# A change to a kernel

A Trainium2 kernel in raw Bass. Each change is traced through the code before it is run; then its result is given, and at the end why.

## The inputs

From the reference program:

~~~python
D_MODEL = 1024
BATCH = 1
SEQ = 512
DEPTH = 2
CHUNK = 64
N_MIXERS = 2
N_SSD_LAYERS = (DEPTH + 1) // 2
N_SWA_LAYERS = DEPTH // 2
EPS = 1e-6
D_FF = 4 * D_MODEL
SSD_HEAD_DIM = 64
SSD_INNER = (3 * D_MODEL) // 2
SSD_HEADS = SSD_INNER // SSD_HEAD_DIM
SSD_GROUPS = 4
SSD_STATE = 128
SSD_CONV = 4
SSD_GN = SSD_GROUPS * SSD_STATE
SSD_CONV_DIM = SSD_INNER + 2 * SSD_GN
SSD_IN = SSD_INNER + SSD_CONV_DIM + SSD_HEADS
SWA_HEAD_DIM = 64
SWA_Q_HEADS = D_MODEL // SWA_HEAD_DIM
SWA_KV_HEADS = 4
SWA_WINDOW = 128
SWA_WINDOW_CHUNKS = SWA_WINDOW // CHUNK
SWA_Q_WIDTH = SWA_Q_HEADS * SWA_HEAD_DIM
SWA_KV_WIDTH = SWA_KV_HEADS * SWA_HEAD_DIM
SWA_IN = SWA_Q_WIDTH + 2 * SWA_KV_WIDTH
MEM_TOKENS = 256
MEM_HEADS = 4
MEM_HEAD_DIM = 128
MEM_WIDTH = MEM_HEADS * MEM_HEAD_DIM
REL_BUCKETS = 32
REL_MAX_DIST = 128
kernel_name = "hybrid_ssd_swa_sink_memxattn_trunk"
~~~

The reference program's inputs, by name, type and shape:

~~~text
x: float32 [1, 512, 1024]
mem: float32 [1, 256, 1024]
ssd_w_in: float32 [1, 1024, 4632]
ssd_conv_w: float32 [1, 4, 2560]
ssd_conv_b: float32 [1, 2560]
ssd_dt_bias: float32 [1, 24]
ssd_A_log: float32 [1, 24]
ssd_D: float32 [1, 24]
ssd_gate_norm: float32 [1, 1536]
ssd_w_out: float32 [1, 2048, 1024]
swa_w_in: float32 [1, 1024, 2048]
swa_sinks: float32 [1, 16]
swa_w_out: float32 [1, 1536, 1024]
rel_bias: float32 [32, 16]
mem_norm: float32 [2, 1024]
w_mem_kv: float32 [2, 1024, 1024]
norm_mix_pre: float32 [2, 1024]
norm_mix_post: float32 [2, 1024]
norm_mlp_pre: float32 [2, 1024]
norm_mlp_post: float32 [2, 1024]
w_up: float32 [2, 1024, 4096]
w_down: float32 [2, 4096, 1024]
~~~

## The kernel

This version passes the check below. Parts that the changes do not touch are left out, as marked.

~~~python
import math
from contextlib import ExitStack
import numpy as np
import concourse.bass as bass
from concourse import mybir
F32 = mybir.dt.float32
F32R = mybir.dt.float32r
ALU = mybir.AluOpType
ACT = mybir.ActivationFunctionType
AX = mybir.AxisListType
P = 128
T, D, FF, M = 512, 1024, 4096, 256
KT, NT, MT = D // P, T // P, M // P
EPS = 1e-6
HD, SH, SG, SR = 64, 24, 4, 6
SI = SH * HD
XBC = SI + 2 * SG * P
TAPS = 4
C_DT, C_QM0 = SI + XBC, SI + XBC + SH
QH, KVH, CH = 16, 4, 64
NCH = T // CH
MH = 4
NBUCKET, REL = 32, 192
LOOK = 3
B_MEM, N_MEM = 0, 0
B_Q0, N_Q0 = 4, 4
B_Z, N_Z, G_Z = 5, 5, 3
B_X, N_X, G_X = 8, 8, 5
B_W0, N_W0 = 13, 13
B_F0, N_F0 = 17, 15
B_KV, N_KV = 33, 27
B_QA, N_QA = 34, 28
B_Q1, N_Q1 = 35, 29
B_QB, N_QB = 36, 30
B_W1, N_W1 = 37, 31
B_F1, N_F1 = 40, 33
N_PANELS = 4 * (B_F1 + 16)
ARENA = 211968
POOL = 83456
# ... lines 40 to 42 left out
def bucket_onehot():
    rel = np.arange(-127, 65)
    n = np.abs(rel)
    f = np.float32
    large = 8 + (np.log(np.maximum(n, 1).astype(f) / f(8)) / f(math.log(16)) * f(8)).astype(np.int32)
    bucket = np.where(rel > 0, 16, 0) + np.where(n < 8, n, np.minimum(large, 15))
    return (np.arange(NBUCKET)[:, None] == bucket[None, :]).astype(f)
def build(nc, a, out):
    ctx = ExitStack()
    with ctx:
        def sem(name):
            return ctx.enter_context(nc.semaphore(name))
        base = (nc.sbuf_base + 31) // 32 * 32
        ctx.enter_context(nc.sbuf_tensor("arena", [P, ARENA // 4], F32))
        pool = base + POOL
        at = [base]
        def put(name, shape, dt=F32, off=None):
            size = int(np.prod(shape[1:])) * 4
            where = at[0] if off is None else pool + int(off * 1024)
            assert where + size <= base + ARENA, name
            if off is None:
                at[0] += (size + 31) // 32 * 32
            return nc.alloc_sbuf_tensor_at(name, shape, dt, offset=where)
# ... lines 66 to 74 left out
        after = put("after", [P, P])
# ... lines 76 to 103 left out
        sz_t = sz[:, :, :, :].rearrange("p t a n -> p t (a n)")
        xbcT = put("xbcT", [P, G_X, 4, T], F32, 24)
        xbc_t = xbcT[:, :, :, :].rearrange("p j b t -> p (j b) t")
        qmT0 = put("qmT0", [P, MH, T], F32, 24)
        mp0 = [put(f"mp0{i}", [P, 2, M], F32, 32 + 2 * i) for i in range(2)]
# ... lines 109 to 111 left out
        xpad = [put(f"xpad{i}", [P, TAPS - 1 + T], F32, 84 + 2.03125 * i) for i in range(2)]
        conv = [put(f"conv{i}", [P, T], F32, 88.0625 + 2 * i) for i in range(2)]
        tanh = [put(f"tanh{i}", [P, T], F32, 80 + 2 * i) for i in range(2)]
        dtw = put("dtw", [P, KT, SH], F32, 85)
        dthi = put("dthi", [P, KT, SH], F32R, 86)
# ... lines 117 to 137 left out
        hidhi = put("hidhi", [P, 4, 4, T], F32R, 24)
        hidlo = put("hidlo", [P, 4, 4, T], F32R, 56)
        kT = put("kT", [CH, KVH, T], F32, 0)
        V = put("V", [P, NT, KVH * CH], F32, 8)
        V2 = put("V2", [P, NT, KVH * CH], F32, 12)
        qmT1 = put("qmT1", [P, MH, T], F32, 16)
        y1hi = put("y1hi", [P, 8, T], F32R, 24)
        y1lo = put("y1lo", [P, 8, T], F32R, 40)
        qT = put("qT", [CH, QH // 2, NCH, 2, CH], F32, 56)
        mp1 = [put(f"mp1{i}", [P, 2, M], F32, 108 + 2 * i) for i in range(2)]
        ymhi1 = put("ymhi1", [P, MH, T], F32R, 92)
        ymlo1 = put("ymlo1", [P, MH, T], F32R, 100)
        pT = [nc.alloc_sbuf_tensor_at(f"pT{i}", [P, 4, 2, CH], F32, offset=kv_at + 8192 + 2048 * i)
              for i in range(2)]
        mpT1 = [put(f"mpT1{i}", [P, MT, T], F32, 116 + 4 * i) for i in range(2)]
        bias = nc.alloc_sbuf_tensor_at("bias", [P, 8, P], F32, offset=kv_at)
        satt = nc.alloc_sbuf_tensor_at("satt", [P, 6, 64], F32, offset=small_at)
        sc = [nc.alloc_sbuf_tensor_at("sc0", [P, 4, P], F32, offset=small_at + 2048),
              put("sc1", [P, 4, P], F32, 90)]
        o_tok = put("o_tok", [P, NT, D], F32, 24)
        g_mem, g_mix_pre, g_mix_post, g_mlp_pre, g_mlp_post = (
            [par[:, 16 * j + 8 * i:16 * j + 8 * i + 8] for i in range(2)] for j in range(5))
        g_gate = par[:, 80:92]
        conv_w = par[:, 92:172].rearrange("p (w j b) -> p w j b", w=TAPS, b=4)
        conv_b = par[:, 172:192].rearrange("p (j b) -> p j b", b=4)
        G = [ctx.enter_context(nc.psum_tensor(f"G{i}", [P, 512], F32)) for i in range(4)]
        X = [ctx.enter_context(nc.psum_tensor(f"X{i}", [P, 512], F32)) for i in range(4)]
        Ybank, Obank, Sbank = [X[2], G[1]], [X[3], G[2]], G[0]
        raw_in = [sem(f"raw_in{i}") for i in range(2)]
        hi_done, lo_done = sem("hi_done"), sem("lo_done")
        panel_done = sem("panel_done")
        out_ready = sem("out_ready")
        bank_free = [sem(f"bank_free{i}") for i in range(4)]
        mem_in, x_in, par_in, dtw_in, bc_in = (
            sem(n) for n in ("mem_in", "x_in", "par_in", "dtw_in", "bc_in"))
        rel_in, sink_in, bias_in = sem("rel_in"), sem("sink_in"), sem("bias_in")
        consts = sem("consts")
        dve_step, pool_step = sem("dve_step"), sem("pool_step")
        eps_done = sem("eps_done")
        par_tr, par_done = sem("par_tr"), sem("par_done")
        rel_mm, rel_sb, rel_out = sem("rel_mm"), sem("rel_sb"), sem("rel_out")
        tr_ready = sem("tr_ready")
        h_ready = sem("h_ready")
        sq_ready, sq_used = sem("sq_ready"), sem("sq_used")
        hsq_ready, hsq_added = sem("hsq_ready"), sem("hsq_added")
        cmean_ready, croot_ready, diag_ready, rrow_ready = (
            sem(n) for n in ("cmean_ready", "croot_ready", "diag_ready", "rrow_ready"))
        rstd_ready = sem("rstd_ready")
        root_ready = sem("root_ready")
        u_ready, uhi_ready, ulo_ready = sem("u_ready"), sem("uhi_ready"), sem("ulo_ready")
        psq_ready, psq_added = sem("psq_ready"), sem("psq_added")
        xbc_step = sem("xbc_step")
        z_tanh, conv_step, conv_ready, x_tanh, xbc_done = (
            sem(n) for n in ("z_tanh", "conv_step", "conv_ready", "x_tanh", "xbc_done"))
        dthi_done, dtlo_done, dt_mm, dt_copied, dt_tr = (
            sem(n) for n in ("dthi_done", "dtlo_done", "dt_mm", "dt_copied", "dt_tr"))
        dt_act, dt_dve = sem("dt_act"), sem("dt_dve")
        cs_mm, cs_exp = sem("cs_mm"), sem("cs_exp")
        s_tr, s_xread, s_bread, s_cb, s_cbm = (
            sem(n) for n in ("s_tr", "s_xread", "s_bread", "s_cb", "s_cbm"))
        s_in, s_seg, s_exp, s_m = sem("s_in"), sem("s_seg"), sem("s_exp"), sem("s_m")
        s_xdec, s_st, s_state, s_decayed = (
            sem(n) for n in ("s_xdec", "s_st", "s_state", "s_decayed"))
        s_off, s_y, s_yread, s_gated, s_gsq = (
            sem(n) for n in ("s_off", "s_y", "s_yread", "s_gated", "s_gsq"))
        gate_root, gate_done = sem("gate_root"), sem("gate_done")
        y_tr, y_hi, y_lo = sem("y_tr"), sem("y_hi"), sem("y_lo")
        ma_s, ma_neg, ma_exp, ma_p, ma_tr, ma_pT, ma_o, ma_hi, ma_lo = (
            sem(n) for n in ("ma_s", "ma_neg", "ma_exp", "ma_p", "ma_tr", "ma_pT", "ma_o", "ma_hi", "ma_lo"))
        hidsq_done, hhi_done, hid_done = sem("hidsq_done"), sem("hhi_done"), sem("hid_done")
        v2_done = sem("v2_done")
        a_s, a_sb, a_neg, a_exp, a_p, a_tr, a_pT, a_o, a_hi, a_lo = (
            sem(n) for n in ("a_s", "a_sb", "a_neg", "a_exp", "a_p", "a_tr", "a_pT", "a_o", "a_hi", "a_lo"))
        o_tr, o_sent = sem("o_tr"), sem("o_sent")
        o_copied = [sem(f"o_copied{i}") for i in range(2)]
        skew = nc.dram_tensor("bias_rows", (QH, CH * REL), F32, kind="Internal").ap()
        def group_ready(eng, n, p_end, b):
            if b < 3:
                eng.wait_ge(out_ready, 3 * n + b + 1)
            else:
                eng.wait_ge(panel_done, p_end)
        block = ctx.enter_context(nc.Block())
        @block.sync
        def _(sp):
            def load(src, blk, q):
                if not (isinstance(blk, int) and 4 * blk + q < 2):
                    sp.wait_ge(lo_done, 4 * blk + q - 1)
                sp.dma_start(raw[q % 2][:, :, :], src).then_inc(raw_in[q % 2], 16)
            def view(w, c0, groups):
                return w[:, c0:c0 + 512 * groups].rearrange("(q k p) (j n) -> q j p k n", k=2, p=P, n=512)
            sp.dma_start(mem_tok[:, :, :], a["mem"][0].rearrange("(t p) d -> p t d", p=P)).then_inc(mem_in, 16)
            v = [view(a["w_mem_kv"][i], 0, 2) for i in range(2)]
            for q in range(2):
                load(v[0][q, 0], B_MEM, q)
            sp.dma_start(x_tok[:, :, :], a["x"][0].rearrange("(t p) d -> p t d", p=P)).then_inc(x_in, 16)
            for n in range(4):
                for q in range(4):
                    if 4 * n + q >= 2:
                        load(v[n // 2][q, n % 2], B_MEM + n, q)
            v = view(a["ssd_w_in"][0], C_QM0, 1)
            for q in range(4):
                load(v[q, 0], B_Q0, q)
            v = view(a["ssd_w_in"][0], 0, G_Z)
            with sp.Fori(0, G_Z) as j:
                for q in range(4):
                    load(v[q, j], B_Z + j, q)
            v = view(a["ssd_w_in"][0], SI, G_X)
            with sp.Fori(0, G_X) as j:
                for q in range(4):
                    load(v[q, j], B_X + j, q)
            v = view(a["ssd_w_out"][0], 0, 2)
            with sp.Fori(0, 2) as j:
                for q in range(8):
                    load(v[q, j], B_W0 + 2 * j + q // 4, q % 4)
            def mlp(i, blk):
                up = view(a["w_up"][i], 0, 8)
                down = a["w_down"][i].rearrange("(f q k p) (j n) -> f q j p k n", f=2, q=8, k=2, n=512)
                for f in range(2):
                    with sp.Fori(0, 4) as j:
                        for q in range(4):
                            load(up[q, 4 * f + j], blk + 8 * f + j, q)
                    with sp.Fori(0, 2) as j:
                        for q in range(8):
                            load(down[f, q, j], blk + 8 * f + 4 + 2 * j + q // 4, q % 4)
            mlp(0, B_F0)
            v = view(a["swa_w_in"][0], QH * CH, 1)
            for q in range(4):
                load(v[q, 0], B_KV, q)
            for blk, c0 in ((B_QA, 0), (B_Q1, (QH + 2 * KVH) * CH), (B_QB, 512)):
                v = view(a["swa_w_in"][0], c0, 1)
                for q in range(4):
                    load(v[q, 0], blk, q)
            v = view(a["swa_w_out"][0], 0, 2)
            for n in range(12):
                load(v[n % 6, n // 6], B_W1 + n // 4, n % 4)
            mlp(1, B_F1)
            o = out[0].rearrange("(t p) d -> p t d", p=P)
            for x in range(KT // 2):
                cols = slice(2 * P * x, 2 * P * x + 2 * P)
                for half in range(2):
                    sp.wait_ge(o_copied[half], x + 1)
                sp.dma_start(o[:, :, cols], o_tok[:, :, cols]).then_inc(o_sent, 16)
            sp.wait_ge(o_sent, 16 * (KT // 2))
        @block.gpsimd
        def _(ps):
            ps.memset(ident[:, :], 0.0).then_inc(pool_step, 1)
            ps.memset(upper[:, :], 1.0).then_inc(pool_step, 1)
            ps.memset(after[:, :], 1.0).then_inc(pool_step, 1)
            ps.wait_ge(pool_step, 3)
            ps.affine_select(out=ident[:, :], in_=ident[:, :], compare_op=ALU.not_equal, fill=1.0,
                             base=0, pattern=[[-1, P]], channel_multiplier=1).then_inc(consts, 1)
            ps.memset(mean[:, :], 1.0 / D).then_inc(consts, 1)
            ps.affine_select(out=upper[:, :], in_=upper[:, :], compare_op=ALU.is_ge, fill=0.0,
                             base=0, pattern=[[1, P]], channel_multiplier=-1).then_inc(consts, 1)
            ps.affine_select(out=after[:, :], in_=after[:, :], compare_op=ALU.is_gt, fill=0.0,
                             base=0, pattern=[[-1, P]], channel_multiplier=1).then_inc(consts, 1)
            ps.memset(ones[:, :], 1.0).then_inc(consts, 1)
            ps.wait_ge(rel_out, 16)
            with ps.Fori(0, G_X) as j:
                for b in range(4):
                    ps.wait_ge(x_tanh, 4 * j + b + 1)
                    ps.tensor_tensor(xbcT[:, j, b, :], tanh[b % 2][:, :], conv[b % 2][:, :],
                                     ALU.mult).then_inc(xbc_step, 1)
                    ps.wait_ge(xbc_step, 4 * j + b + 1)
                    ps.tensor_tensor(xbcT[:, j, b, :], xbcT[:, j, b, :], conv[b % 2][:, :],
                                     ALU.add).then_inc(xbc_done, 1)
            ps.wait_ge(consts, 5)
            ps.wait_ge(dt_dve, 12)
            ps.wait_ge(cs_exp, 1)
            dA, aft, tot = (small[:, r, :].rearrange("p (t h) -> p t h", t=NT) for r in (R_DA, R_AFT, R_TOT))
            def decay(u):
                c, g = divmod(u, SG)
                gh = slice(SR * g, SR * g + SR)
                ps.wait_ge(s_state, u - SG + 1)
                ps.wait_ge(s_off, u - SG + 1)
                ps.tensor_tensor(state[:, gh, :], state[:, gh, :],
                                 tot[:, c, gh].unsqueeze(2).to_broadcast([P, SR, HD]),
                                 ALU.mult).then_inc(s_decayed, 1)
            for c in range(NT):
                for g in range(SG):
                    u = SG * c + g
                    for r in range(2):
                        h0 = SR * g + 3 * r
                        if u >= 1:
                            ps.wait_ge(s_seg, 2 * u + r - 1)
                        ps.tensor_tensor(seg_in[r][:, :, :], upper[:, :].unsqueeze(1).to_broadcast([P, 3, P]),
                                         dA[:, c, h0:h0 + 3].unsqueeze(2).to_broadcast([P, 3, P]),
                                         ALU.mult).then_inc(s_in, 1)
                    if SG < u <= SG * (NT - 1):
                        decay(u - 1)
                    if c == NT - 1:
                        continue
                    gh = slice(SR * g, SR * g + SR)
                    ps.wait_ge(s_xread, 6 * (c + 1))
                    if u >= 2:
                        ps.wait_ge(s_st, u - 1)
                    ps.tensor_tensor(Xdec[u % 2][:, :, :], Xdt[:, gh, :],
                                     aft[:, c, gh].unsqueeze(2).to_broadcast([P, SR, HD]),
                                     ALU.mult).then_inc(s_xdec, 1)
            def add_squares(m):
                for k in range(1, KT):
                    ps.wait_ge(hsq_ready, 8 * (m - 2) + k + 1)
                    if k >= 2:
                        ps.wait_ge(hsq_added, 7 * (m - 2) + k - 1)
                    ps.tensor_tensor(sqsum[:, :], sqsum[:, :], sq[k % 2][:, :], ALU.add).then_inc(hsq_added, 1)
            add_squares(2)
            add_squares(3)
            for b in (2, 3):
                ps.wait_ge(bank_free[b], N_KV + 1)
            ps.tensor_copy(V2[0:CH, :, :], V[0:CH, :, :]).then_inc(v2_done, 1)
            ps.tensor_copy(V2[CH:P, 1:NT, :], V[CH:P, 0:NT - 1, :]).then_inc(v2_done, 1)
            add_squares(4)
        @block.scalar
        def _(act):
            rows = (("mem_norm", 0, 16), ("norm_mix_pre", 16, 16), ("norm_mix_post", 32, 16),
                    ("norm_mlp_pre", 48, 16), ("norm_mlp_post", 64, 16), ("ssd_gate_norm", 80, 12))
            for name, r0, n in rows:
# ... lines 355 to 367 left out
            def hi(blk, q):
                if isinstance(blk, int) and 4 * blk + q >= N_PANELS:
                    return
                act.wait_ge(raw_in[q % 2], 32 * blk + 16 * (q // 2) + 16)
                if not (isinstance(blk, int) and blk == 0):
                    act.wait_ge(panel_done, 4 * blk + q - 3)
                act.activation(whi[q][:, :, :], raw[q % 2][:, :, :], ACT.Copy).then_inc(hi_done, 1)
            def ahead(blk, qs=range(4)):
                for q in qs:
                    hi(blk + (q + LOOK) // 4, (q + LOOK) % 4)
            def squares(m, src, bufs):
                cols = src.shape[2]
                for k in range(KT):
                    act.wait_ge(h_ready, 8 * m + k + 1)
                    if k >= 2:
                        act.wait_ge(sq_used, S0[m] + k - 1)
                    act.activation(bufs[k % 2][:, 0:cols], src[:, k, :], ACT.Square).then_inc(sq_ready, 1)
            def root(m, dst):
                act.wait_ge(sq_used, S0[m] + KT)
                act.activation(dst, X[0][:, 0:dst.shape[1]], ACT.Sqrt, bias=eps[:, 0:1]).then_inc(root_ready, 1)
            def u_hi(c0, dst, bufs):
                for k in range(KT):
                    act.wait_ge(u_ready, c0 + k + 1)
                    act.activation(dst[:, k, :], bufs[k % 2][:, 0:dst.shape[2]], ACT.Copy).then_inc(uhi_ready, 1)
            def root_column(n):
                act.wait_ge(cmean_ready, n + 1)
                act.activation(rcol[:, 0, :], X[0][:, 0:NT], ACT.Sqrt, bias=eps[:, 0:1]).then_inc(croot_ready, 1)
            def root_row(m):
                root_column(2 * m - 3)
                act.wait_ge(rrow_ready, 2 * m - 2)
                act.activation(rstd[:, :], X[1][:, :], ACT.Copy).then_inc(rstd_ready, 1)
            def pre_norm(m, gain):
                for k in range(KT):
                    act.wait_ge(h_ready, 8 * m + k + 1)
                    act.activation(uhi[:, k, :], hT[:, k, :], ACT.Copy, scale=gain[:, k:k + 1]).then_inc(uhi_ready, 1)
                    if k == 0:
                        act.wait_ge(cmean_ready, 2 * m - 3)
                        dst = sqsum
                    else:
                        if k >= 3:
                            act.wait_ge(hsq_added, 7 * (m - 2) + k - 2)
                        dst = sq[k % 2]
                    act.activation(dst[:, :], hT[:, k, :], ACT.Square).then_inc(hsq_ready, 1)
            def mem_copy(i, j):
                n = 2 * i + j
                for b in range(4):
                    group_ready(act, N_MEM + n, 4 * (B_MEM + n) + 4, b)
                    dst = memKT[i][:, b, :] if j == 0 else memV[i][:, b // 2, M * (b % 2):M * (b % 2) + M]
                    act.activation(dst, G[b][:, 0:M], ACT.Copy).then_inc(bank_free[b], 1)
# ... lines 417 to 422 left out
            act.dma_start(skew.rearrange("h (q r) -> h q r", r=REL),
                          rel_t[:, :].unsqueeze(1).to_broadcast([QH, CH, REL])).then_inc(rel_out, 16)
            squares(0, memT, sq0)
            hi(0, 2)
# ... lines 427 to 442 left out
            def memory_exp(i, mp, B, n):
                act.wait_ge(ma_neg, 8 * i + n + 1)
                if n >= 2:
                    act.wait_ge(ma_tr, 8 * i + n - 1)
                for t in range(2):
                    j = 2 * n + t
                    act.activation(mp[n % 2][:, t, :], B[n % 2][:, M * t:M * t + M], ACT.Exp,
                                   bias=msum[:, 1, j:j + 1], accum_out=msum[:, 2, j:j + 1]).then_inc(ma_exp, 1)
            def memory_step(i, mp, mpT, yh, B, n):
                h, tp = divmod(n, 2)
                act.wait_ge(ma_tr, 8 * i + n + 1)
                act.activation(mpT[h % 2][:, :, 256 * tp:256 * tp + 256],
                               B[2][:, :].rearrange("p (m n) -> p m n", m=MT), ACT.Copy).then_inc(ma_pT, 1)
                if n + 1 < 2 * MH:
                    memory_exp(i, mp, B, n + 1)
                if tp == 0 and h >= 1:
                    memory_out(i, yh, B, h - 1)
            def memory_out(i, yh, B, h):
                act.wait_ge(ma_o, 4 * i + h + 1)
                act.activation(yh[:, h, :], B[3][:, :], ACT.Copy).then_inc(ma_hi, 1)
# ... lines 463 to 466 left out
            for j in range(G_Z):
# ... lines 468 to 485 left out
                for b in range(4):
                    group_ready(act, N_Z + j, 4 * (B_Z + j) + 4, b)
                    if b >= 2 or j >= 1:
                        act.wait_ge(bank_free[(b + 2) % 4], N_Z + j + b // 2)
                    act.activation(tanh[b % 2][:, :], G[b][:, :], ACT.Tanh, scale=0.5).then_inc(z_tanh, 1)
            with act.Fori(0, G_X) as j:
                ahead(B_X + j)
                def x_copy(b):
                    group_ready(act, N_X + j, 4 * (B_X + j) + 4, b)
                    act.activation(xpad[b % 2][:, TAPS - 1:], G[b][:, :], ACT.Copy)
                    act.wait_ge(xbc_done, 4 * j + b + 1)
                    act.activation(conv[b % 2][:, :], G[b][:, :], ACT.Identity, scale=conv_w[:, TAPS - 1, j, b:b + 1],
                                   bias=conv_b[:, j, b:b + 1]).then_inc(bank_free[b], 1)
                def x_tanh_of(b):
                    act.wait_ge(conv_ready, 4 * j + b + 1)
                    act.activation(tanh[b % 2][:, :], conv[b % 2][:, :], ACT.Tanh).then_inc(x_tanh, 1)
                x_copy(0)
                x_copy(1)
# ... lines 504 to 511 left out
            def gate_square(u):
                c, g = divmod(u, SG)
                act.wait_ge(s_gated, u + 1)
                act.activation(ysq[:, :], sz_t[:, c, 384 * g:384 * g + 384], ACT.Square,
                               accum_out=gsum[:, 0, u:u + 1]).then_inc(s_gsq, 1)
# ... lines 517 to 538 left out
            act.activation(gsum[:, 1, :], gsum[:, 0, :], ACT.Sqrt, bias=eps[:, 0:1],
                           scale=SG / SI).then_inc(gate_root, 1)
            act.wait_ge(rel_out, 16)
            rowsv = skew[:, CH - 1:CH - 1 + CH * (REL - 1)].rearrange("(r s) (q n) -> s q r n", s=2, n=REL - 1)
            for s in range(2):
# ... lines 544 to 547 left out
            def post_square(m, k, buf, src):
                if k >= 2:
                    act.wait_ge(psq_added, 8 * m + k - 1)
                act.activation(buf, src, ACT.Square).then_inc(psq_ready, 1)
            def out_proj(n0, blk, pan, m):
                act.activation(eps[:, 4:5], eps[:, 0:1], ACT.Sqrt)
                for j in range(2):
                    for q in range(pan):
                        x = pan * j + q
                        ahead(blk + x // 4, (x % 4,))
                    for b in range(4):
                        group_ready(act, n0 + j, 4 * blk + pan * (j + 1), b)
                        act.activation(outT[:, j, b, :], G[b][:, :], ACT.Copy).then_inc(bank_free[b], 1)
                        act.wait_ge(bank_free[b], n0 + j + 1)
                        post_square(m, 4 * j + b, sq[b % 2][:, :], outT[:, j, b, :])
            def mlp(i, n0, blk):
# ... lines 564 to 570 left out
                    def square(b):
                        act.wait_ge(bank_free[b], n0 + 6 * f + j + 1)
                        act.activation(sq[b % 2][:, :], ub[b % 2][:, :], ACT.Square).then_inc(hidsq_done, 1)
                    def hid_hi(b):
                        act.wait_ge(hidsq_done, c + b + 1)
                        act.activation(hidhi[:, j, b, :], sq[b % 2][:, :], ACT.Copy).then_inc(hhi_done, 1)
# ... lines 577 to 584 left out
                for f in range(2):
                    with act.Fori(1 - f, 4) as j:
                        up(f, j)
                    for j in range(2):
# ... lines 589 to 615 left out
            def w_exp(u):
                w = P if u % NCH else CH
                act.wait_ge(a_neg, u + 1)
                act.activation(satt[:, 2, 4 * u:4 * u + 4], satt[:, 4, 4 * u:4 * u + 4], ACT.Exp).then_inc(a_exp, 1)
                for r in range(4):
                    act.activation(sc[u % 2][:, r, 0:w], sc[u % 2][:, r, 0:w], ACT.Exp,
                                   bias=satt[:, 1, 4 * u + r:4 * u + r + 1],
                                   accum_out=satt[:, 3, 4 * u + r:4 * u + r + 1]).then_inc(a_exp, 1)
            def w_out(u):
                hf, c = divmod(u, NCH)
                act.wait_ge(a_o, u + 1)
                act.activation(y1hi[:, 4 * hf:4 * hf + 4, CH * c:CH * c + CH],
                               X[3][:, 0:256].rearrange("p (r q) -> p r q", r=4), ACT.Copy).then_inc(a_hi, 1)
            def w_step(u):
                w = P if u % NCH else CH
                act.wait_ge(a_tr, u + 1)
                act.activation(pT[u % 2][0:w, :, :, :],
                               X[2][0:w, :].rearrange("p (r s q) -> p r s q", r=4, s=2), ACT.Copy).then_inc(a_pT, 1)
                if u + 1 < 2 * NCH:
                    w_exp(u + 1)
                if u >= 1:
                    w_out(u - 1)
# ... lines 638 to 662 left out
        def _(dve):
            steps = [0]
            def link(ins):
                steps[0] += 1
                ins.then_inc(dve_step, 1)
                dve.wait_ge(dve_step, steps[0])
            def lo(blk, q):
                if isinstance(blk, int) and 4 * blk + q >= N_PANELS:
                    return
                dve.wait_ge(hi_done, 4 * blk + q + 1)
                dve.tensor_tensor(wlo[q][:, :, :], raw[q % 2][:, :, :], whi[q][:, :, :].bitcast(F32),
                                  ALU.subtract).then_inc(lo_done, 1)
            def ahead(blk, qs=range(4)):
                for q in qs:
                    lo(blk + (q + LOOK) // 4, (q + LOOK) % 4)
            def u_tiles(c0, src, gain, rt, bufs, hi_t, lo_t):
                def u_lo(k):
                    dve.wait_ge(uhi_ready, c0 + k + 1)
                    dve.tensor_tensor(lo_t[:, k, :], bufs[k % 2][:, 0:cols], hi_t[:, k, :].bitcast(F32),
                                      ALU.subtract).then_inc(ulo_ready, 1)
# ... lines 683 to 691 left out
            def post_add(m, k):
                dve.wait_ge(psq_ready, 8 * m + k + 1)
                if k == 0:
                    dve.tensor_copy(sqsum[:, :], sq[0][:, :]).then_inc(psq_added, 1)
                else:
                    dve.wait_ge(psq_added, 8 * m + k)
                    dve.tensor_tensor(sqsum[:, :], sqsum[:, :], sq[k % 2][:, :], ALU.add).then_inc(psq_added, 1)
            def root_diagonal(n):
                dve.wait_ge(croot_ready, n + 1)
                link(dve.reciprocal(rcol[:, 1, :], rcol[:, 0, :]))
                dve.tensor_tensor(ub[1][:, :].rearrange("p (t n) -> p t n", t=NT),
                                  ident[:, :].unsqueeze(1).to_broadcast([P, NT, P]),
                                  rcol[:, 1, :].unsqueeze(2).to_broadcast([P, NT, P]), ALU.mult).then_inc(diag_ready, 1)
            def post_norm(m, gain, gain_pre=None, blk=None):
                def u_lo(k):
                    dve.wait_ge(uhi_ready, U0[m + 2] + k + 1)
                    dve.scalar_tensor_tensor(out=ulo[:, k, :], in0=hT[:, k, :], scalar=gain_pre[:, k:k + 1],
                                             in1=uhi[:, k, :].bitcast(F32), op0=ALU.mult,
                                             op1=ALU.subtract).then_inc(ulo_ready, 1)
# ... lines 711 to 714 left out
                for k in range(KT):
# ... lines 716 to 720 left out
                    dve.wait_ge(dve_step, steps[0])
                    dve.tensor_tensor(hT[:, k, :], hT[:, k, :], ub[k % 2][:, :], ALU.add).then_inc(h_ready, 1)
                if gain_pre is not None:
                    u_lo(KT - 1)
            def pre_root(m):
                dve.wait_ge(h_ready, 8 * m + 8)
                root_diagonal(2 * m - 3)
# ... lines 728 to 755 left out
            def dt_link(ins):
                n_dt[0] += 1
                ins.then_inc(dt_dve, 1)
                dve.wait_ge(dt_dve, n_dt[0])
            def row(r):
                return small[:, r, :]
            def by_tile(r):
                return small[:, r, :].rearrange("p (t h) -> p t h", t=NT)
            def head_row(v, n=NT):
                return v.unsqueeze(1).to_broadcast([P, n, SH])
            def softplus():
                dve.wait_ge(dt_tr, 1)
                dve.wait_ge(bc_in, 48)
                dt_link(dve.tensor_tensor(by_tile(R_RAW), X[1][:, 0:NT * SH].rearrange("p (t h) -> p t h", t=NT),
                                          head_row(bcast[:, 0, :]), ALU.add))
                dt_link(dve.scalar_tensor_tensor(out=row(R_ABS), in0=row(R_RAW), scalar=-1.0, in1=row(R_RAW),
                                                 op0=ALU.mult, op1=ALU.max))
                dve.wait_ge(dt_act, 2)
                dt_link(dve.tensor_scalar(row(R_1E), row(R_E), 1.0, None, ALU.add))
                dt_link(dve.tensor_scalar(row(R_E1), row(R_1E), 1.0, None, ALU.subtract))
                dt_link(dve.scalar_tensor_tensor(out=row(R_T), in0=row(R_E1), scalar=0.0, in1=row(R_E),
                                                 op0=ALU.is_equal, op1=ALU.mult))
                dt_link(dve.tensor_scalar(row(R_E1), row(R_E1), 1e-30, None, ALU.max))
                dt_link(dve.reciprocal(row(R_Q), row(R_E1)))
                dt_link(dve.tensor_tensor(row(R_Q), row(R_Q), row(R_E), ALU.mult))
                dve.wait_ge(dt_act, 3)
                dt_link(dve.tensor_tensor(row(R_Q), row(R_Q), row(R_LN), ALU.mult))
                dt_link(dve.tensor_tensor(row(R_Q), row(R_Q), row(R_T), ALU.add))
                dt_link(dve.scalar_tensor_tensor(out=row(R_DT), in0=row(R_RAW), scalar=0.0, in1=row(R_Q),
                                                 op0=ALU.max, op1=ALU.add))
                dt_link(dve.scalar_tensor_tensor(out=by_tile(R_DA), in0=by_tile(R_DT), scalar=-1.0,
                                                 in1=head_row(small[:, R_A, 0:SH]), op0=ALU.mult, op1=ALU.mult))
            def maxima(i, B, n):
                j = 2 * n
                dve.wait_ge(ma_s, 8 * i + n + 1)
                link(dve.tensor_reduce(msum[:, 0, j:j + 2], B[n % 2][:, :].rearrange("p (t n) -> p t n", t=2),
                                       AX.X, ALU.max))
                dve.tensor_scalar(msum[:, 1, j:j + 2], msum[:, 0, j:j + 2], -1.0, None, ALU.mult).then_inc(ma_neg, 1)
            def memory_lo(i, yh, yl, B, h):
                dve.wait_ge(ma_hi, 4 * i + h + 1)
                dve.tensor_tensor(yl[:, h, :], B[3][:, :], yh[:, h, :].bitcast(F32), ALU.subtract).then_inc(ma_lo, 1)
            def memory_step(i, mp, yh, yl, B, n):
                h, tp = divmod(n, 2)
                j = 2 * n
                dve.wait_ge(ma_exp, 16 * i + 2 * n + 2)
                link(dve.reciprocal(msum[:, 3, j:j + 2], msum[:, 2, j:j + 2]))
                dve.tensor_tensor(mp[tp][:, :, :], mp[tp][:, :, :],
                                  msum[:, 3, j:j + 2].unsqueeze(2).to_broadcast([P, 2, M]), ALU.mult).then_inc(ma_p, 1)
                if n + 1 < 2 * MH:
                    maxima(i, B, n + 1)
                if tp == 0 and h >= 1:
                    memory_lo(i, yh, yl, B, h - 1)
            ahead(B_Q0)
            for j in range(G_Z):
                for q in range(4):
                    ahead(B_Z + j, (q,))
                    n = 4 * j + q - 2
                    if n == -2:
                        softplus()
                    elif n == -1:
                        maxima(0, X, 0)
                    elif n < 2 * MH:
                        memory_step(0, mp0, ymhi0, ymlo0, X, n)
                    elif n == 2 * MH:
                        memory_lo(0, ymhi0, ymlo0, X, MH - 1)
                for b in range(4):
                    dve.wait_ge(z_tanh, 4 * j + b + 1)
                    dve.scalar_tensor_tensor(out=sz[:, b, j, :], in0=tanh[b % 2][:, :], scalar=1.0,
                                             in1=G[b][:, :], op0=ALU.add, op1=ALU.mult).then_inc(bank_free[b], 1)
            for i in range(2):
                dve.memset(xpad[i][:, 0:TAPS - 1], 0.0).then_inc(xbc_done, 1)
            dve.wait_ge(xbc_done, 2)
            with dve.Fori(0, G_X) as j:
                ahead(B_X + j)
                for b in range(4):
                    dve.wait_ge(bank_free[b], N_X + j + 1)
                    c, x = conv[b % 2][:, :], xpad[b % 2]
                    for n, w in enumerate((2, 1, 0)):
                        if n > 0:
                            dve.wait_ge(conv_step, 8 * j + 2 * b + n)
                        dve.scalar_tensor_tensor(out=c, in0=x[:, w:w + T], scalar=conv_w[:, w, j, b:b + 1], in1=c,
                                                 op0=ALU.mult, op1=ALU.add).then_inc(conv_ready if w == 0 else conv_step, 1)
            cs, dt = by_tile(R_CS), by_tile(R_DT)
            def masked(u):
                g = u % SG
                for r in range(2):
                    dve.wait_ge(s_exp, 2 * u + r + 1)
                    if u >= 1:
                        dve.wait_ge(s_y, u)
                    dve.tensor_tensor(Mseg[r][:, :, :], Eseg[r][:, :, :],
                                      CBm[:, g:g + 1, :].to_broadcast([P, 3, P]), ALU.mult).then_inc(s_m, 1)
            def finish(u):
                c, g = divmod(u, SG)
                gh = slice(SR * g, SR * g + SR)
                if c > 0:
                    dve.wait_ge(s_off, u - SG + 1)
                    dve.tensor_tensor(yoff[:, :, :], Obank[g % 2][:, 0:384].rearrange("p (h d) -> p h d", d=HD),
                                      cs[:, c, gh].unsqueeze(2).to_broadcast([P, SR, HD]), ALU.mult)
                dve.wait_ge(s_y, u + 1)
                dve.tensor_tensor(yacc[:, gh, :], Ybank[g % 2][:, 0:384].rearrange("p (h d) -> p h d", d=HD),
                                  yacc[:, gh, :], ALU.add).then_inc(s_yread, 1)
                dve.wait_ge(s_yread, u + 1)
                if c > 0:
                    link(dve.tensor_tensor(yacc[:, gh, :], yacc[:, gh, :], yoff[:, :, :], ALU.add))
                zv = sz_t[:, c, 384 * g:384 * g + 384]
                dve.scalar_tensor_tensor(out=zv, in0=yacc[:, gh, :].rearrange("p h d -> p (h d)"), scalar=0.5,
                                         in1=zv, op0=ALU.mult, op1=ALU.mult).then_inc(s_gated, 1)
                if c < NT - 1:
                    dve.wait_ge(s_st, u + 1)
                    new = Sbank[:, 0:384].rearrange("p (h d) -> p h d", d=HD)
                    if c == 0:
                        dve.tensor_copy(state[:, gh, :], new).then_inc(s_state, 1)
                    else:
                        dve.wait_ge(s_decayed, u - SG + 1)
                        dve.tensor_tensor(state[:, gh, :], new, state[:, gh, :], ALU.add).then_inc(s_state, 1)
            dve.wait_ge(cs_exp, 1)
            for c in range(NT):
                if c > 0:
                    dve.wait_ge(s_y, SG * c)
                    dve.wait_ge(s_xdec, SG * c)
                    dve.wait_ge(s_gated, SG * c)
                for j in range(3):
                    dve.wait_ge(s_tr, 4 * c + j + 1)
                    hs = slice(8 * j, 8 * j + 8)
                    xv = G[j][:, :].rearrange("p (h d) -> p h d", d=HD)
                    dve.tensor_tensor(Xdt[:, hs, :], xv, dt[:, c, hs].unsqueeze(2).to_broadcast([P, 8, HD]),
                                      ALU.mult).then_inc(s_xread, 1)
                    dve.tensor_tensor(yacc[:, hs, :], xv, bcast[:, 2, hs].unsqueeze(2).to_broadcast([P, 8, HD]),
                                      ALU.mult).then_inc(s_xread, 1)
                dve.wait_ge(s_xread, 6 * (c + 1))
                dve.wait_ge(s_cb, c + 1)
                dve.tensor_tensor(CBm[:, :, :], G[3][:, :].rearrange("p (g l) -> p g l", g=SG),
                                  upper[:, :].unsqueeze(1).to_broadcast([P, SG, P]), ALU.mult).then_inc(s_cbm, 1)
                dve.wait_ge(s_cbm, c + 1)
# ... lines 890 to 905 left out
            def out_proj(blk, pan, m):
                for j in range(2):
                    for q in range(pan):
                        x = pan * j + q
                        ahead(blk + x // 4, (x % 4,))
                    for b in range(4):
                        post_add(m, 4 * j + b)
            def mlp(i, n0, blk):
# ... lines 914 to 921 left out
                    def relu(b):
                        group_ready(dve, n0 + 6 * f + j, 4 * (blk + 8 * f + j) + 4, b)
                        dve.scalar_tensor_tensor(out=ub[b % 2][:, :], in0=G[b][:, :], scalar=0.0,
                                                 in1=rstd[:, :], op0=ALU.max, op1=ALU.mult).then_inc(bank_free[b], 1)
                    def hid_lo(b):
                        dve.wait_ge(hhi_done, c + b + 1)
                        dve.tensor_tensor(hidlo[:, j, b, :], sq[b % 2][:, :], hidhi[:, j, b, :].bitcast(F32),
                                          ALU.subtract).then_inc(hid_done, 1)
# ... lines 930 to 937 left out
                for f in range(2):
                    with dve.Fori(1 - f, 4) as j:
                        up(f, j)
                    for j in range(2):
# ... lines 942 to 944 left out
                        if f == 1:
                            for b in range(4):
                                group_ready(dve, n, 4 * b0 + 8, b)
                                dve.wait_ge(bank_free[b], n0 + 5 + j)
                                dve.tensor_tensor(outT[:, j, b, :], G[b][:, :], outT[:, j, b, :],
                                                  ALU.add).then_inc(bank_free[b], 1)
                                if b >= 1:
                                    post_add(2 * i + 1, 4 * j + b - 1)
# ... lines 953 to 967 left out
            def queries(n, blk, j):
                for b in range(4):
                    group_ready(dve, n, 4 * blk + 4, b)
                    for s in range(2):
                        half = slice(CH * s, CH * s + CH)
                        tt = dve.tensor_tensor(qT[:, 4 * j + b, :, s, :],
                                               G[b][half, :].rearrange("p (c q) -> p c q", q=CH),
                                               rstd[half, :].rearrange("p (c q) -> p c q", q=CH), ALU.mult)
                    tt.then_inc(bank_free[b], 1)
# ... lines 977 to 984 left out
            def w_scores(u):
# ... lines 986 to 993 left out
                for to, n, frm in parts:
                    last = dve.scalar_tensor_tensor(out=sc[u % 2][:, :, to:to + n], in0=s[:, :, to:to + n],
                                                    scalar=float(CH) ** -0.5, in1=bias[:, heads, frm:frm + n],
                                                    op0=ALU.mult, op1=ALU.add)
                last.then_inc(a_sb, 1)
                dve.wait_ge(a_sb, u + 1)
                link(dve.tensor_reduce(satt[:, 0, cols], sc[u % 2][:, :, 0:w], AX.X, ALU.max))
                link(dve.scalar_tensor_tensor(out=satt[:, 1, cols], in0=satt[:, 0, cols], scalar=-1.0,
                                              in1=sinkb[:, 1, heads], op0=ALU.mult, op1=ALU.min))
                dve.tensor_tensor(satt[:, 4, cols], satt[:, 1, cols], sinkb[:, 0, heads], ALU.add).then_inc(a_neg, 1)
            def w_norm(u):
                w = P if u % NCH else CH
                cols = slice(4 * u, 4 * u + 4)
                dve.wait_ge(a_exp, 5 * u + 5)
                link(dve.tensor_tensor(satt[:, 5, cols], satt[:, 2, cols], satt[:, 3, cols], ALU.add))
                link(dve.reciprocal(satt[:, 5, cols], satt[:, 5, cols]))
                dve.tensor_tensor(sc[u % 2][:, :, 0:w], sc[u % 2][:, :, 0:w],
                                  satt[:, 5, cols].unsqueeze(2).to_broadcast([P, 4, w]), ALU.mult).then_inc(a_p, 1)
            def w_lo(u):
                hf, c = divmod(u, NCH)
                where = (slice(None), slice(4 * hf, 4 * hf + 4), slice(CH * c, CH * c + CH))
                dve.wait_ge(a_hi, u + 1)
                dve.tensor_tensor(y1lo[where], X[3][:, 0:256].rearrange("p (r q) -> p r q", r=4),
                                  y1hi[where].bitcast(F32), ALU.subtract).then_inc(a_lo, 1)
            def w_step(u):
                w_norm(u)
                if u + 1 < 2 * NCH:
                    w_scores(u + 1)
                if u >= 1:
                    w_lo(u - 1)
# ... lines 1024 to 1051 left out
        def _(pe):
# ... lines 1053 to 1073 left out
            def weights_still(x_of):
                def form(b, s, k, kt):
                    xh, xl = x_of(kt)
                    cols = slice(P * b, P * b + P)
                    o = G[b][:, 0:xh.shape[1]]
                    return [(o, whi[s][:, k, cols], xh, True), (o, whi[s][:, k, cols], xl, False),
                            (o, wlo[s][:, k, cols], xh, False)]
                return form
            def x_still(hi_t, lo_t):
                def form(b, s, k, kt):
                    rows = slice(P * b, P * b + P)
                    return [(G[b][:, :], hi_t[:, kt, rows], whi[s][:, k, :], True),
                            (G[b][:, :], lo_t[:, kt, rows], whi[s][:, k, :], False),
                            (G[b][:, :], hi_t[:, kt, rows], wlo[s][:, k, :], False)]
                return form
            def x_still_mem(hi_t, lo_t):
                def form(b, s, k, kt):
                    rows, cols = slice(P * (b // 2), P * (b // 2) + P), slice(M * (b % 2), M * (b % 2) + M)
                    o = G[b][:, 0:M]
                    return [(o, hi_t[:, kt, rows], whi[s][:, k, cols], True),
                            (o, lo_t[:, kt, rows], whi[s][:, k, cols], False),
                            (o, hi_t[:, kt, rows], wlo[s][:, k, cols], False)]
                return form
            def keys_values(b, s, k, kt):
                if b < 2:
                    return weights_still(u_of)(b, s, k, kt)
                todo = []
                for t in range(2):
                    rows = slice(P * (2 * b - 4 + t), P * (2 * b - 4 + t) + P)
                    o = G[b][:, 256 * t:256 * t + 256]
                    todo += [(o, uhi[:, kt, rows], whi[s][:, k, 256:], t == 0),
                             (o, ulo[:, kt, rows], whi[s][:, k, 256:], False),
                             (o, uhi[:, kt, rows], wlo[s][:, k, 256:], False)]
                return todo
            def u_of(kt):
                return uhi[:, kt, :], ulo[:, kt, :]
            def u_wait(c0):
                return lambda kt: pe.wait_ge(ulo_ready, c0 + kt + 1)
            def mean_square(m, src, cols):
                if m > 0:
                    pe.wait_ge(root_ready, m)
                for k in range(KT):
                    pe.wait_ge(sq_ready, S0[m] + k + 1)
                    pe.matmul(X[0][:, 0:cols], mean[:, :], src[k % 2][:, 0:cols],
                              start=(k == 0), stop=(k == KT - 1)).then_inc(sq_used, 1)
            def mean_column(n):
                for t in range(NT):
                    mm = pe.matmul(X[0][:, t:t + 1], sqsum[:, P * t:P * t + P], mean[:, 0:1], start=True, stop=True)
                mm.then_inc(cmean_ready, 1)
            def root_row(n):
                pe.wait_ge(diag_ready, n + 1)
                pe.matmul(X[1][:, :], ones[:, :], ub[1][:, :], start=True, stop=True).then_inc(rrow_ready, 1)
            def post_mean(m):
                pe.wait_ge(psq_added, 8 * m + 8)
                mean_column(2 * m)
                if m % 2:
                    pe.wait_ge(rstd_ready, m)
                root_row(2 * m)
            def pre_mean(m):
                def after_bank(q, b):
                    if (q, b) == (2, 1):
                        pe.wait_ge(hsq_added, 7 * (m - 1))
                        mean_column(2 * m - 3)
                    if (q, b) == (3, 0):
                        pe.wait_ge(h_ready, 8 * m + 8)
                        root_row(2 * m - 3)
                return after_bank
# ... lines 1141 to 1168 left out
            def memory_scores(i, q, B, n):
                h, tp = divmod(n, 2)
                if n >= 2:
                    pe.wait_ge(ma_exp, 16 * i + 2 * n - 2)
                for t in range(2):
                    rows = slice(P * (2 * tp + t), P * (2 * tp + t) + P)
                    mm = pe.matmul(B[tp][:, M * t:M * t + M], q[:, h, rows], memKT[i][:, h, :],
                                   start=True, stop=True)
                mm.then_inc(ma_s, 1)
            def memory_values(i, mpT, B, h):
                pe.wait_ge(ma_pT, 8 * i + 2 * h + 2)
                if 4 * i + h >= 1:
                    pe.wait_ge(ma_lo, 4 * i + h)
                for mt in range(MT):
                    mm = pe.matmul(B[3][:, :], memV[i][:, mt, P * h:P * h + P], mpT[h % 2][:, mt, :],
                                   start=(mt == 0), stop=(mt == MT - 1))
                mm.then_inc(ma_o, 1)
# ... lines 1186 to 1226 left out
            for j in range(G_Z):
                gemm(N_Z + j, B_Z + j, 4, x_still(uhi, ulo), u_wait(U0[1]), after_bank=z_behind(j))
            with pe.Fori(0, G_X) as j:
                gemm(N_X + j, B_X + j, 4, weights_still(u_of), u_wait(U0[1]))
            pe.wait_ge(consts, 5)
# ... lines 1232 to 1235 left out
            def segments(u):
                for r in range(2):
                    pe.wait_ge(s_in, 2 * u + r + 1)
                    if u >= 1:
                        pe.wait_ge(s_exp, 2 * u + r - 1)
                    pe.matmul(X[r][:, 0:384], after[:, :], seg_in[r][:, :, :].rearrange("p a n -> p (a n)"),
                              start=True, stop=True).then_inc(s_seg, 1)
            def unit(u):
# ... lines 1244 to 1264 left out
                mm.then_inc(s_y, 1)
            pe.wait_ge(xbc_done, 22)
            pe.wait_ge(cs_exp, 1)
            for c in range(NT):
                chunk = slice(P * c, P * c + P)
                for j in range(4):
                    if c == 0:
                        pe.wait_ge(bank_free[j], N_X + G_X)
                    elif j == 0:
                        pe.wait_ge(s_state, SG * c)
# ... lines 1275 to 1302 left out
            def y0_of(kt):
                if kt < 12:
                    return y0hi[:, kt, :], y0lo[:, kt, :]
                return ymhi0[:, kt - 12, :], ymlo0[:, kt - 12, :]
            def y0_wait(kt):
                if kt < 12:
                    pe.wait_ge(y_lo, kt + 1)
                else:
                    pe.wait_ge(ma_lo, kt - 11)
# ... lines 1312 to 1317 left out
            def mlp(i, n0, blk):
                def hid_of(kt):
                    return hidhi[:, kt // 4, kt % 4, :], hidlo[:, kt // 4, kt % 4, :]
                for f in range(2):
                    if f == 0:
                        gemm(n0, blk, 4, weights_still(u_of), u_wait(U0[2 * i + 2]), after_bank=pre_mean(2 * i + 2))
                    with pe.Fori(1 - f, 4) as j:
                        gemm(n0 + 6 * f + j, blk + 8 * f + j, 4, weights_still(u_of), u_wait(U0[2 * i + 2]))
                    with pe.Fori(0, 2) as j:
                        gemm(n0 + 6 * f + 4 + j, blk + 8 * f + 4 + 2 * j, 8, weights_still(hid_of),
                             lambda kt: pe.wait_ge(hid_done, 32 * i + 16 * f + kt + 1))
# ... lines 1329 to 1363 left out
            def w_transposes(u):
                w = P if u % NCH else CH
                pe.wait_ge(a_p, u + 1)
                if u >= 1:
                    pe.wait_ge(a_pT, u)
                for r in range(4):
                    tr = pe.transpose(X[2][0:w, P * r:P * r + P], sc[u % 2][:, r, 0:w], ident[:, :])
                tr.then_inc(a_tr, 1)
# ... lines 1372 to 1405 left out
            def y1_of(kt):
                if kt < 8:
                    return y1hi[:, kt, :], y1lo[:, kt, :]
                return ymhi1[:, kt - 8, :], ymlo1[:, kt - 8, :]
            def y1_wait(kt):
                if kt < 8:
                    pe.wait_ge(a_lo, 2 * NCH)
                else:
                    pe.wait_ge(ma_lo, 4 + kt - 7)
# ... lines 1415 to 1426 left out
_INS = ["x", "mem", "ssd_w_in", "ssd_conv_w", "ssd_conv_b", "ssd_dt_bias", "ssd_A_log", "ssd_D",
        "ssd_gate_norm", "ssd_w_out", "swa_w_in", "swa_sinks", "swa_w_out", "rel_bias", "mem_norm",
        "w_mem_kv", "norm_mix_pre", "norm_mix_post", "norm_mlp_pre", "norm_mlp_post", "w_up", "w_down"]
def kernel(**inputs):
    import concourse.bacc as bacc
    from concourse.bass_utils import run_bass_kernel_spmd
    nc = bacc.Bacc("TRN2", target_bir_lowering=False, num_devices=1)
# ... lines 1434 to 1436 left out
    aps = {name: nc.dram_tensor(f"in_{name}", v.shape, mybir.dt.from_np(v.dtype), kind="ExternalInput").ap()
           for name, v in given.items()}
    out = nc.dram_tensor("out", (1, T, D), F32, kind="ExternalOutput").ap()
# ... lines 1440 to 1443 left out
~~~

## The check

Each version is built for the chip and then run in the instruction-level simulator with its race detector on. The run must end, and the outputs must be finite and agree with the reference within bounds. A version can fail by a data race, a semaphore race, a deadlock, NaN or inf, wrong values, a read of memory that it has not written, or a refusal by the build. The simulator fills memory that was never written with NaN and refuses most reads of bytes that still belong to an earlier tile. The race detector takes semaphore waits and drains, with what follows from them, as order. Queue order serves between TensorE's matmuls and transposes, except in the row-tile case below; on another engine it does not order a compute instruction's write after an earlier compute instruction's read, whatever the distance. It also counts as data races, when nothing orders them, two engines on one PSUM bank and 32-partition quadrant, reads included; two matmuls from different row tiles of one tiling mode into one bank and quadrant; and two Pool instructions in which different Q7 cores both read or both write the same 16 partitions, the cores being counted from each operand's start partition. A wait on an engine's compute instruction covers its earlier compute instructions. Most reads of SBUF or PSUM bytes last written under another tensor's name are refused, padding included.

## Change 1, to the kernel above

~~~diff
--- before.py
+++ after.py
@@ -186,7 +186,6 @@
         root_ready = sem("root_ready")
         u_ready, uhi_ready, ulo_ready = sem("u_ready"), sem("uhi_ready"), sem("ulo_ready")
         psq_ready, psq_added = sem("psq_ready"), sem("psq_added")
-        xbc_step = sem("xbc_step")
         z_tanh, conv_step, conv_ready, x_tanh, xbc_done = (
             sem(n) for n in ("z_tanh", "conv_step", "conv_ready", "x_tanh", "xbc_done"))
         dthi_done, dtlo_done, dt_mm, dt_copied, dt_tr = (
@@ -292,15 +291,6 @@
             ps.affine_select(out=after[:, :], in_=after[:, :], compare_op=ALU.is_gt, fill=0.0,
                              base=0, pattern=[[-1, P]], channel_multiplier=1).then_inc(consts, 1)
             ps.memset(ones[:, :], 1.0).then_inc(consts, 1)
-            ps.wait_ge(rel_out, 16)
-            with ps.Fori(0, G_X) as j:
-                for b in range(4):
-                    ps.wait_ge(x_tanh, 4 * j + b + 1)
-                    ps.tensor_tensor(xbcT[:, j, b, :], tanh[b % 2][:, :], conv[b % 2][:, :],
-                                     ALU.mult).then_inc(xbc_step, 1)
-                    ps.wait_ge(xbc_step, 4 * j + b + 1)
-                    ps.tensor_tensor(xbcT[:, j, b, :], xbcT[:, j, b, :], conv[b % 2][:, :],
-                                     ALU.add).then_inc(xbc_done, 1)
             ps.wait_ge(consts, 5)
             ps.wait_ge(dt_dve, 12)
             ps.wait_ge(cs_exp, 1)
@@ -825,9 +815,10 @@
             for i in range(2):
                 dve.memset(xpad[i][:, 0:TAPS - 1], 0.0).then_inc(xbc_done, 1)
             dve.wait_ge(xbc_done, 2)
+            dve.wait_ge(rel_out, 16)
             with dve.Fori(0, G_X) as j:
                 ahead(B_X + j)
-                for b in range(4):
+                def convolve(b):
                     dve.wait_ge(bank_free[b], N_X + j + 1)
                     c, x = conv[b % 2][:, :], xpad[b % 2]
                     for n, w in enumerate((2, 1, 0)):
@@ -835,6 +826,15 @@
                             dve.wait_ge(conv_step, 8 * j + 2 * b + n)
                         dve.scalar_tensor_tensor(out=c, in0=x[:, w:w + T], scalar=conv_w[:, w, j, b:b + 1], in1=c,
                                                  op0=ALU.mult, op1=ALU.add).then_inc(conv_ready if w == 0 else conv_step, 1)
+                def silu(b):
+                    dve.wait_ge(x_tanh, 4 * j + b + 1)
+                    dve.scalar_tensor_tensor(out=xbcT[:, j, b, :], in0=tanh[b % 2][:, :], scalar=1.0,
+                                             in1=conv[b % 2][:, :], op0=ALU.add, op1=ALU.mult).then_inc(xbc_done, 1)
+                convolve(0)
+                for b in range(1, 4):
+                    convolve(b)
+                    silu(b - 1)
+                silu(3)
             cs, dt = by_tile(R_CS), by_tile(R_DT)
             def masked(u):
                 g = u % SG
~~~

### Trace

1. Hunks in order.
 - Hunk 1 deletes the semaphore `xbc_step`.
 - Hunk 2 deletes the Pool loop of 5 trips, each of four pairs of multiply and add, over `tanh`, `conv` and `xbcT`. Its waits on `rel_out` 16, `x_tanh` and `xbc_step`, and its `xbc_done` increments, go too.
 - Hunk 3 adds `dve.wait_ge(rel_out, 16)` on DVE and turns the tap loop into `convolve(b)`.
 - Hunk 4 adds `silu(b)`, one DVE instruction reading `tanh` and `conv`, writing `xbcT` and incrementing `xbc_done`. The order becomes c0, c1, s0, c2, s1, c3, s2, s3.

2. Arithmetic and legality. The old code formed tanh·conv and added conv. The new one forms `(tanh + 1.0) * conv` with `op0=ALU.add, op1=ALU.mult`. These agree up to rounding. All three operands are fp32 [128, 512] views in SBUF, so no PSUM read is involved. The form already appears in the `sz` instruction. The printed uses of `xbc_step` are all removed.

3. The `xbc_done` count. Two memsets give 2, and twenty `silu` give 22, matching `pe.wait_ge(xbc_done, 22)`. All increments now come from DVE. ACT at index i = 4j+b waits for i+1:
 - i = 0 and i = 1 need 1 and 2, met by the memsets.
 - i = 2 needs 3, which is silu 0.
 - i = 3 needs 4, which is silu 1.
 - i = 4 (j = 1, b = 0) needs 5, which is silu 2.
 - i = 19 needs 20, which is silu 17.

 So a rewrite of `conv[b % 2]` always follows the `silu` that read that buffer two indices before. `dve.wait_ge(xbc_done, 2)` can be met only by the memsets, because no `silu` has issued by then.

4. Can DVE and ACT block each other? The ACT order after `x_copy(1)` is partly left out. The waits limit it: `x_copy(2)` needs silu 0, hence `x_tanh` 1, so tanh 0 precedes copy 2; likewise tanh 1 precedes copy 3.
 - j = 0: c0 needs `bank_free[0]` from copy 0; c1 needs copy 1. Both copies issue first.
 - s0 needs `x_tanh` 1, which needs `conv_ready` 1 from c0.
 - c2 needs copy 2, which needs s0; s0 is already ahead of c2.
 - s1 needs tanh 1, which needs c1, already done. It does not matter whether ACT issues copy 2 before or after tanh 1, since copy 2 needs only s0.
 - c3 needs copy 3, which needs s1, which is ahead of it.
 - s2 and s3 need tanh 2 and 3, which need c2 and c3.

 At the trip boundary, ACT copy 0 of j+1 needs silu 2 of j. DVE reaches `ahead(B_X + j + 1)` after s3, and s3 waits only on trip j. The `hi` copies of the next trip do not stand before trip j's tanh in the printed body. The last trip, j = 4, closes the same way with indices 16 to 19. No cycle appears.

5. Does the interleaving disturb the taps? `conv_step` gains two per `convolve`, and the wait `8 * j + 2 * b + n` gives 1, 2 for b = 0 and 3, 4 for b = 1; for j = 4, b = 3 it gives 39, 40. `silu` does not touch that semaphore. The in-place taps therefore remain ordered, which matters because the Trainium skill's VectorE page says the drain does not make a same-engine read-after-write safe.

6. Does `silu` read finished data? The last tap increments `conv_ready`; ACT waits for it, reads `conv`, writes `tanh` and increments `x_tanh`; DVE waits for `x_tanh`. Both operands are ordered by that chain. ACT's read of `conv` and the `silu` read are both reads.

7. Write after read on `tanh` and `xpad`. At i = 2, ACT overwrites `tanh[0]` after `conv_ready` 3. That needs c2, c2 needs copy 2's `bank_free`, and copy 2 waited for silu 0. So the reader is finished. `xpad[0]` is rewritten before the `xbc_done` wait in `x_copy(2)`, but tanh 0 precedes it on ACT and waited for `conv_ready` 1, covering c0's taps. Later trips repeat this: copy 0 of j+1 follows tanh 2.

8. Bytes under `xbcT`, offsets 24 to 64 KiB, were `qmT0`, `mp0` and others. The first `silu` waits for `x_tanh` 1, the wait the Pool multiply had, and that chain runs through ACT's bank wait to PE. The `rel_out` wait, which covers the DMA read of `rel_t`, now stands on DVE ahead of every `silu`. That DMA is issued by ACT long before the X loop, so the wait cannot starve. PE's reads of `xbcT` wait for 22.

9. What did Pool lose? It now goes straight from `consts` to `dt_dve` 12 and `cs_exp` 1, then writes `seg_in[0]` and `seg_in[1]` at u = 0 with no further wait. The old loop's waits had ordered Pool behind `x_tanh` 20 and behind its own reads up to the last multiply. Could `seg_in` now overlay something still in use?
 - `cs_exp` is an ACT signal fed by `cs_mm`, whose PE instruction must lie after the X gemm, near the left-out lines following `pe.wait_ge(consts, 5)`. ACT's X loop precedes it, so taps, tanh writes and the gemm's operand reads are covered, as is `rel_out` through `xbc_done`.
 - What `cs_exp` does not show to cover is silu 18 and 19, since ACT waits only for `xbc_done` 20. Their operands are `tanh` at 80 to 84 KiB and `conv` at 88.06 to 92.06 KiB, and their output is `xbcT`.

10. The address of `seg_in` is in left-out lines. In the earlier code the last add's read of `conv[1]` and its write of `xbcT` were also not waited for by Pool before `seg_in`, and Pool queue order is not enough for a write after a read. So an overlay on `conv[1]` or on that `xbcT` slot was already excluded. An overlay on `tanh` or `conv[0]` was covered by `xbc_step` 20 and would now be open. No printed line places `seg_in` there.

11. Pool's later writes. At u = 1 it waits for `s_seg` 1, and PE issues segments after its `xbc_done` 22 wait. `Xdec` waits for `s_xread` 6, which follows `s_tr` and so the same wait. Only the first two `seg_in` writes remain thinly ordered.

12. Weighing. Counts, buffer reuse, queue interleaving and values all close on printed lines. The riskiest new access is DVE's write of `xbcT` with its reads of `conv` and `tanh`, closed by `dve.wait_ge(rel_out, 16)`, `dve.wait_ge(x_tanh, 4 * j + b + 1)` and ACT's `act.wait_ge(xbc_done, 4 * j + b + 1)`. The residual doubt is a data race if `seg_in` lies over `tanh` or `conv[0]`. The forecast is a pass.

Verdict before the run: it passes the check (chance of passing: 85 in 100).

### Result

The version passed the check.

## Why change 1 passed

A near version failed with a data race:

~~~text
RaceCondition: Single-core race (core 0)
WRITE(xbcT_97) without proper synchronization with prior op READ(rel_t_95) that updates rel_out to 16, but this WRITE only waited on rel_out >= 0. The prior op is SDMA packets on HWDGE queue of Activation (qActDynamicHW) engines 0,1,2,3,4,5,6,7,8,9,10,11,12,13,14,15 (#15 on engine 0).
Prior Instruction I-1145 : ACT DMACopy wait:S[rel_sb]>=1 out=[dt.float32@bias_rows_set:[[192, 1024], [1, 1], [1, 192]]] in=[dt.float32@rel_t_95_set:[[192, 16], [0, 64], [1, 192]]] queue=qActDynamicHW mode=Copy oob_is_err=True cce_op=AluOpType.bypass single_packet=False ant_dge_precooked=False  update:S[rel_out]+=16
[cut]
~~~

From that version to this one:

~~~diff
--- before.py
+++ after.py
@@ -816,4 +816,5 @@
                 dve.memset(xpad[i][:, 0:TAPS - 1], 0.0).then_inc(xbc_done, 1)
             dve.wait_ge(xbc_done, 2)
+            dve.wait_ge(rel_out, 16)
             with dve.Fori(0, G_X) as j:
                 ahead(B_X + j)
~~~

The easiest place to break was the write of `xbcT`. Before the change Pool made that write, behind `ps.wait_ge(rel_out, 16)`. The change deletes that block, wait included, and lets DVE write `xbcT` in `silu`. What keeps it right is the added `dve.wait_ge(rel_out, 16)`, which stands on DVE ahead of the loop.

The near version differs in that line alone. Its message names `WRITE(xbcT_97)` against `READ(rel_t_95)`, the read being the DMA on `qActDynamicHW` that increments `rel_out`, and says the write "only waited on rel_out >= 0". So the two names share bytes, and no other wait on DVE, `x_tanh` included, orders the write behind that DMA. The rule is from the message; the Trainium skill's DMA page agrees that a DMA is known to be complete only at its full increment, here 16.

The other reuse closes in the code. `xbc_done` reaches 2 from the memsets plus 20 from `silu`, so `pe.wait_ge(xbc_done, 22)` still holds. ACT's `act.wait_ge(xbc_done, 4 * j + b + 1)` lets `conv[b % 2]` be rewritten only after the `silu` that read it two indices earlier. The order `convolve(b)` then `silu(b - 1)` meets that wait without a cycle.

The trace in hindsight. The forecast was right. Step 8 decided it: it places the `rel_out` wait on DVE ahead of every `silu` and ties it to the DMA read of `rel_t`, the very pair that the near version's message names. Steps 3, 4 and 7 closed the counts and the buffer reuse. Step 4 rests partly on ACT's left-out loop order, and steps 9 and 10 on the unseen address of `seg_in`. The pass settles step 10's doubt for the simulator: no race was found between the first `seg_in` writes and the last two `silu` instructions. A chip run is not run.

To carry over. When a block moves from one engine to another, list the waits that stood in front of it, including those that only free the bytes of its output from a DMA's read, and check that each one its accesses still need is performed by the new engine, or follows from its other waits, before the access that it guards.
